# A change to a kernel

A Trainium2 kernel in raw Bass. Each change is traced through the code before it is run; then its result is given, and at the end why.

## The inputs

From the reference program:

~~~python
D_MODEL = 1024
BATCH = 1
SEQ = 256
DEPTH = 2
N_MEM = 256
D_MIX = D_MODEL
CONV_HEADS = 4
CONV_DIM = D_MIX // 4
CONV_WIDTH = 3
REC_HEADS = 4
REC_DIM = D_MIX // 2
REC_HEAD_DIM = REC_DIM // REC_HEADS
REC_EXPAND = 128
REC_FDIM = REC_HEADS * REC_EXPAND
CHUNK = 64
POOL_DIM = D_MIX - CONV_DIM - REC_DIM
POOL_WINDOWS = (2, 4, 8, 16)
POOL_GROUP = POOL_DIM // len(POOL_WINDOWS)
D_IN = 3 * CONV_DIM + 2 * REC_FDIM + 2 * REC_DIM + POOL_DIM
CA_HEADS = 4
CA_HEAD_DIM = D_MODEL // CA_HEADS
D_FF = 2816
ALPHA = (2.0 * DEPTH) ** 0.25
BETA = (8.0 * DEPTH) ** -0.25
LN_EPS = 1e-5
RMS_EPS = 1e-6
DEPTH_2 = 1
PLE_DIM = 256
LRU_WIDTH = D_MODEL
LRU_BLOCKS = 8
LRU_BLOCK = LRU_WIDTH // LRU_BLOCKS
CONV_WIDTH_2 = 4
LRU_C = 8.0
LRU_A_MIN = 0.9
LRU_A_MAX = 0.999
GLA_HEADS = 4
GLA_DK = D_MODEL // 2 // GLA_HEADS
GLA_DV = D_MODEL // GLA_HEADS
GLA_RANK = 16
GLA_TAU = 16.0
GLA_CHUNK = 64
N_EXPERTS = 32
TOP_K = 4
D_FF_2 = D_MODEL
SWIGLU_LIMIT = 7.0
SWIGLU_ALPHA = 1.702
def setup_inputs(seed=0):
    out = dict(first_inputs(seed))
    for name, value in second_inputs(seed + 1).items():
        if name != "x":
            out[name + "_2"] = value
    return out
def setup_inputs(seed=0):
    import zlib
    import numpy as np
    out = dict(_drawn_inputs(seed))
    spreads = {}
    factors = {'rec_norm_g': 4.74,
     'pool_scale': 3.691,
     'ln2_g_2': 8.66,
     'ln2_b_2': 8.146,
     'w_ple_gate_2': 23.656,
     'b_ple_gate_2': 200.0,
     'p_2': 5.97,
     'w_ple_2': 5.932}
    for name, (base, spread) in spreads.items():
        noise = np.random.default_rng([zlib.crc32(name.encode()), seed]).standard_normal(out[name].shape)
        drawn = base * np.exp(spread * noise) if base else spread * noise
        out[name] = __import__('jax').numpy.asarray(drawn.astype(out[name].dtype))
    for name, factor in factors.items():
        out[name] = (out[name] * factor).astype(out[name].dtype)
    return out
~~~

## The kernel

This version passes the check below. Parts that the changes do not touch are left out, as marked.

~~~python
from contextlib import ExitStack, contextmanager
import numpy as np
import concourse.bass as bass
from concourse import mybir
F32 = mybir.dt.float32
F32R = mybir.dt.float32r
U8 = mybir.dt.uint8
ALU = mybir.AluOpType
ACT = mybir.ActivationFunctionType
AX = mybir.AxisListType
P = 128
T = 256
TT = T // P
D = 1024
DT = D // P
# ... lines 16 to 19 left out
RING = 12
SLOT = 2048
# ... lines 22 to 26 left out
EXPERTS = 32
TOPK = 4
LIMIT = 7.0
CAP = 64
SIG_ALPHA = 1.702
# ... lines 32 to 37 left out
Q, K, PR, SU, FQ, FK, AA, AX_, V, Y = 0, 1024, 2048, 3072, 4096, 5120, 6144, 7168, 7680, 9728
MEMT, KT, VM, CC, UP = 11776, 13824, 15872, 17920, 18432
PU, SA, SB, PM, TC = 8704, 18948, 19492, 20036, 20548
XC, XA, R, IG, TH = 11776, 13824, 13824, 15904, 17952
WORK = 20804
# ... lines 43 to 49 stand in the diff
    def __init__(self):
        self.place, self.per = {}, {}
        self.old_place, self.old_per = None, None
        self.slots = {}
        self.iters = {}
# ... lines 55 to 57 left out
class Line:
    def __init__(self, book, sem, key, unit=1):
        self.book, self.sem, self.key, self.unit = book, sem, key, unit
        self.n, self.loops = 0, []
    def add(self, name):
        self.n += 1
        assert (self.key, name) not in self.book.place, (self.key, name)
        self.book.place[self.key, name] = (self.n, tuple(self.loops))
        return self.sem
    def at(self, name, plus=0, **iters):
        if self.book.old_place is None:
            return 1
        n, loops = self.book.old_place[self.key, name]
        v = plus + n
        for loop in loops:
            per = self.book.old_per[self.key, loop]
            it = iters[loop] if loop in iters else self.book.iters[loop]
            if per and not (isinstance(it, int) and it == 0):
                v = v + it * per
        return v * self.unit
@contextmanager
def counted(book, eng, name, n, lines, also=None):
    start = [ln.n for ln in lines]
    for ln in lines:
        ln.loops.append(name)
    with eng.Fori(0, n) as it:
        book.iters[name] = it
        if also:
            book.iters[also] = it
        yield it
    del book.iters[name]
    for ln, s in zip(lines, start):
        ln.loops.pop()
        ln.book.per[ln.key, name] = ln.n - s
        ln.n = s + (ln.n - s) * n
class Fork:
    def __init__(self, book, eng, name, lines):
        self.book, self.eng, self.name, self.lines = book, eng, name, lines
# ... lines 96 to 130 left out
def program(nc, book, a):
    book.iters = {}
    with ExitStack() as ctx:
        def sb(name, shape, dt=F32):
            return ctx.enter_context(nc.sbuf_tensor(name, shape, dt))
        def line(name, unit=1):
            return Line(book, ctx.enter_context(nc.semaphore(name)), name, unit)
        with nc.sbuf_tensor("ring", [P, RING, SLOT], F32) as ring, nc.sbuf_tensor("work", [P, WORK], F32) as work:
            pass
        ring_halves = [sb(f"ring_halves{i}", [P, SLOT], F32R) for i in range(RING)]
        work_halves, at = {}, 0
# ... lines 142 to 148 left out
        hn = sb("hn", [P, TT, D])
        hT = sb("hT", [P, DT, T])
        ident = sb("ident", [P, P])
# ... lines 152 to 165 left out
        epsc = sb("epsc", [P, 3])
        smax = sb("smax", [P, HEADS, TT])
# ... lines 168 to 175 stand in the diff
        dve_done = line("dve_done")
        pool_done = line("pool_done")
        hi_done = line("hi_done")
        lo_done = line("lo_done")
        sel_ready = line("sel_ready")
        h_ready = line("h_ready")
        x_in = [line(f"x_in{t}", 16) for t in range(TT)]
        lnp_in = line("lnp_in", 16)
# ... lines 184 to 189 stand in the diff
        order = split_order()
        place_of = {name: n for n, name in enumerate(order)}
        def w(off, size, shape=None, **kw):
            v = work[:, off:off + size]
            return v.rearrange(shape, **kw) if shape else v
# ... lines 195 to 218 left out
        def t_bank(tag, t):
            first = 4 + 2 * t if tag[0] == "B" else 2 * t if tag[0] != 1 else 2 - 2 * t
# ... lines 221 to 233 left out
        def tail_of(tag):
# ... lines 235 to 238 left out
            return ["w2o1", "w2o2", "w2o3"]
        def before_ln(tag):
# ... lines 241 to 246 stand in the diff
        def plain(eng):
            eng.sem_inc(passed, 1)
        block = ctx.enter_context(nc.Block())
        @block.sync
        def _(sp):
            xin = a["x"].rearrange("a (t p) n -> p (a t) n", p=P)
            sp.dma_start(ident[:], a["c_ident"]).then_inc(x_in[0].add("ident"), 16)
            for t in range(TT):
                sp.dma_start(h[:, t, :], xin[:, t, :]).then_inc(x_in[t].add("x"), 16)
            pos, size = [0], [WH]
            def load(name, src, shape, part=P, **kw):
# ... lines 258 to 265 left out
                dst = ring[0:part, s, 0:n]
                if shape:
                    dst = dst.rearrange(shape, **kw)
                sp.wait_ge(used[s].sem, used[s].at(name))
                sp.dma_start(dst, src).then_inc(loaded[s].sem, 16)
            def load_pair(name, second, src):
                s = pos[0] % RING
                pos[0] += 2
                loaded[s].add(name)
                for x, i in ((name, s), (second, s + 1)):
                    used[i].add(x)
                    slot_of[x] = i
# ... lines 278 to 283 stand in the diff
                return wt.rearrange("(k p) n -> p k n", p=P)[:, k0:k0 + n, :]
            def ln_params(tag, g, b, i=0):
                at = LNP[tag[0]]
                sp.wait_ge(h_ready.sem, h_ready.at(("h", before_ln(tag))))
                if tag[0] == "B":
                    sp.wait_ge(dve_done.sem, dve_done.at("rows"))
# ... lines 290 to 292 left out
            def params():
                sp.dma_start(cnt[:], a["c_cnt"]).then_inc(prm.add("cnt"), 16)
                sp.dma_start(brout[:], a["b_router_2"]).then_inc(prm.add("brout"), 16)
                def row(name, b, at):
                    src = a[name]
# ... lines 298 to 311 left out
                sp.wait_ge(dve_done.sem, dve_done.at("zeros"))
                pool_w = a["pool_w"].rearrange("l g c d -> c (l g) d")
                for L in range(LAYERS):
                    for g in range(4):
                        lo = 64 * (g % 2)
                        sp.dma_start(wpool[lo:lo + 64, L, g // 2, lo:lo + 64], pool_w[:, L * 4 + g, :])\
                            .then_inc(prm.add("all" if (L, g) == (LAYERS - 1, 3) else ("wpool", L, g)), 16)
            lng, lnb = (a[x].rearrange("l j n -> (l j) n") for x in ("ln_g", "ln_b"))
            def ffn(tag, wg, wu, wd):
# ... lines 321 to 324 left out
                def gate(c):
# ... lines 326 to 328 left out
                def down(c):
                    load((tag, "down", c), d[:, L, 2 * c:2 * c + 2, :], "p (k n) -> p k n", k=2)
                gate(0)
                up(0)
                if tag[0] == "f2":
                    sp.wait_ge(pe_full.sem, pe_full.at(("sc", 3, L)))
# ... lines 335 to 351 left out
            for L in range(LAYERS):
# ... lines 353 to 375 left out
                sp.wait_ge(pe_full.sem, pe_full.at(("ms", "r", 1, L)))
# ... lines 377 to 408 left out
            sp.wait_ge(dve_done.sem, dve_done.at("scan"))
            ln_params(("A",), a["ln1_g_2"], a["ln1_b_2"])
            sp.dma_start(w(ROUTER, 256, "p (k n) -> p k n", k=4),
                         a["w_router_2"].rearrange("a (k p r) n -> p (a k) (r n)", p=P, r=2))\
# ... lines 413 to 420 stand in the diff
            wout2 = a["w_out_2"].rearrange("a k n -> (a k) n")
            for j in range(4):
                load(f"w2o{j}", rows(wout2, 2 * j), "p (k n) -> p k n", k=2)
            wup = a["w_up_2"].rearrange("a e (k p r) n -> p (a e) k (r n)", p=P, r=2)
            wdn = a["w_down_2"].rearrange("a e (j p r) n -> p (a e) j (r n)", p=P, r=4)
            sp.wait_ge(pe_full.sem, pe_full.at(("O", "g", 3)))
            sp.dma_start(w(PTOK, 512, "p (t n) -> p t n", t=TT),
                         a["p_2"].rearrange("l a (t p) n -> p (l a t) n", p=P)).then_inc(ple_in.add("ptok"), 16)
            sp.dma_start(w(V, 2048, "p (k n) -> p k n", k=2), rows(a["w_ple_2"].rearrange("a k n -> (a k) n"), 0))\
# ... lines 430 to 440 stand in the diff
            for j in range(4):
                load(f"pg{j}", rows(wpg, 2 * j), "p (k n) -> p k n", k=2)
            out = a["out"].rearrange("a (t p) n -> p (a t) n", p=P)
            for t in range(TT):
                for half in range(2):
                    c = slice(half * 512, half * 512 + 512)
                    sp.wait_ge(dve_done.sem, dve_done.at(("out", t, half)))
                    sp.dma_start(out[:, t, c], h[:, t, c]).then_inc(out_done.add((t, half)), 16)
# ... lines 449 to 455 stand in the diff
            def open_bank(b, name):
                emptied[b].add(name)
                pe.wait_ge(emptied[b].sem, emptied[b].at(name))
            def evacuated(b, name):
                pe.wait_ge(emptied[b].sem, emptied[b].at(name, 1))
            def arrived(name, plus=0):
                s = slot_of[name]
                pe.wait_ge(loaded[s].sem, loaded[s].at(name, plus))
                return s
            def release(mm, name):
                mm.then_inc(used[slot_of[name]].sem, 1)
            def full(mm, name):
                mm.then_inc(pe_full.add(name), 1)
# ... lines 469 to 503 left out
            def transposes(tag, t, src):
# ... lines 505 to 507 left out
                for k in range(DT):
                    if tag != ("x",) and k == 0:
                        pe.wait_ge(dve_done.sem, dve_done.at(("hn half", tag, t)))
# ... lines 511 to 516 left out
                pe.wait_ge(dve_done.sem, dve_done.at(("hn", tag, t)))
# ... lines 518 to 566 left out
            def ffn(tag, before, after):
# ... lines 568 to 574 left out
                def gate_up(c):
                    by_columns((tag, "gate", c), 2 * (c % 2))
                    by_columns((tag, "up", c), 2 * (c % 2) + 1)
# ... lines 578 to 601 left out
                        pe.wait_ge(prm.sem, prm.at("all"))
# ... lines 603 to 716 left out
            def cross_attention(L):
# ... lines 718 to 736 left out
                def weighted(hd, turned_bank, bank):
# ... lines 738 to 740 left out
                    for dd in range(2):
                        for mt in range(2):
                            c0 = hd * 256 + dd * P
# ... lines 744 to 811 left out
            for j in range(2):
                open_bank(2 + j, ("zg", j))
                for kk in range(2):
                    c0 = (2 * j + kk) * P
# ... lines 816 to 906 left out
            pe.wait_ge(tables.sem, tables.at("all"))
# ... lines 908 to 929 left out
            pe.wait_ge(dve_done.sem, dve_done.at("gates"))
            for t in range(TT):
                mm = pe.transpose(ps[0:32, 1, t * P:t * P + P], work[:, GATES + t * 32:GATES + t * 32 + 32], ident[:])
# ... lines 933 to 938 stand in the diff
                        mm = pe.matmul(ps[:, 4 + 2 * t + half, :], work[0:32, GT + t * P:GT + t * P + P],
                                       work[0:32, BDOWN + half * 512:BDOWN + half * 512 + 512], start=True, stop=True)
                full(mm, ("bd", branch))
            def open_acc(name):
                for b in range(4, 8):
                    open_bank(b, name)
            def whole_rows(name, lhs, is_first, is_last, here=False):
                s = slot_of[name] if here else arrived(name)
                for kk in range(2):
# ... lines 948 to 954 stand in the diff
                open_bank(2, name)
                for k in range(DT):
                    for t in range(TT):
                        mm = pe.matmul(ps[:, 2, k * CAP:k * CAP + CAP], h[:, t, strip(("A",), k)],
                                       work[:, GS + t * CAP:GS + t * CAP + CAP], start=(t == 0), stop=(t == TT - 1))
                mm.then_inc(pe_full.add(name), 1)
            def combine(name):
                for t in range(TT):
                    for half in range(2):
                        lo = half * CAP
                        mm = pe.matmul(ps[:, 4 + 2 * t + half, :], work[lo:lo + CAP, GGT + t * P:GGT + t * P + P],
                                       work[lo:lo + CAP, YS:YS + 512], start=False, stop=False,
                                       skip_group_check=True)
                    if name == "last":
                        full(mm, (name, t))
                if name != "last":
                    full(mm, name)
            def few():
                pe.wait_ge(h_ready.sem, h_ready.at(("h", ("A",))))
                pe.wait_ge(dve_done.sem, dve_done.at("rows"))
# ... lines 975 to 1064 stand in the diff
                row = arrived("bpg")
                for b in range(4):
                    open_bank(b, ("pg", branch))
                    o = 512 * (b % 2)
                    mm = pe.matmul(ps[:, b, :], ones[0:1, :], ring[0:1, row, o:o + 512], start=True, stop=False)
                mm.then_inc(used[row].sem, 1)
# ... lines 1071 to 1083 left out
            last = ("B",)
# ... lines 1085 to 1109 left out
        def _(act):
            def done(ins, name):
                ins.then_inc(act_done.add(name), 1)
            def mine(name):
                act.wait_ge(act_done.sem, act_done.at(name))
            def copy_out(bank, dst, src=None):
                nc.scalar.copy(dst, ps[:, bank, :] if src is None else src).then_inc(emptied[bank].sem, 1)
            def pe_group(name):
                act.wait_ge(pe_full.sem, pe_full.at(name))
            def bank_empty(b, name):
                act.wait_ge(emptied[b].sem, emptied[b].at(name, 1))
            def high(name):
                s = slot_of[name]
                act.wait_ge(loaded[s].sem, loaded[s].at(name))
# ... lines 1124 to 1290 left out
            def cross_attention(L):
# ... lines 1292 to 1294 left out
                def expo(hd):
                    b = hd % 2
                    act.wait_ge(dve_done.sem, dve_done.at(("nm", hd, L)))
                    for t in range(TT):
                        ins = nc.scalar.activation(work[:, FQ + 512 * b + t * T:FQ + 512 * b + t * T + T],
                                                   ps[:, b, t * T:t * T + T], ACT.Exp, bias=smax[:, hd, t:t + 1],
                                                   scale=1.0 / 16, accum_out=ssum[:, hd, t:t + 1])
                        if t == 1:
                            ins.then_inc(emptied[b].sem, 1)
                def turned(hd, bank):
                    pe_group(("pT", hd, L))
                    copy_out(bank, w(FK + 512 * (hd % 2), 512))
# ... lines 1307 to 1425 left out
            for j in range(4):
# ... lines 1427 to 1431 left out
                nc.scalar.activation(work[:, TH + 512 * (j % 2):TH + 512 * (j % 2) + 512], ps[:, j % 2, :],
                                     ACT.Sigmoid).then_inc(emptied[j % 2].sem, 1)
# ... lines 1434 to 1468 left out
            pe_group("gT")
            nc.scalar.copy(work[0:32, GT:GT + T], ps[0:32, 1, 0:T]).then_inc(emptied[1].sem, 1)
            embedded(1, 1)
# ... lines 1472 to 1499 stand in the diff
            with act.If(n < CAP + 1):
                few()
                fork.end("few", [0])
# ... lines 1503 to 1515 left out
            def gate(t, half):
                b = 2 * t + half
                nc.scalar.activation(w(SGB + 512 * b, 512), ps[:, b, :], ACT.Sigmoid).then_inc(emptied[b].sem, 1)
# ... lines 1519 to 1526 left out
        def _(dve):
            v = nc.vector
            links = [0]
            def done(ins, name):
                ins.then_inc(dve_done.add(name), 1)
            def link(ins):
                links[0] += 1
                name = ("link", links[0])
                ins.then_inc(dve_done.add(name), 1)
                dve.wait_ge(dve_done.sem, dve_done.at(name))
            def mine(name):
                dve.wait_ge(dve_done.sem, dve_done.at(name))
            def pe_group(name):
                dve.wait_ge(pe_full.sem, pe_full.at(name))
            def act_event(name):
                dve.wait_ge(act_done.sem, act_done.at(name))
            def bank_empty(b, name, **iters):
                dve.wait_ge(emptied[b].sem, emptied[b].at(name, 1, **iters))
# ... lines 1545 to 1927 left out
            def best(t):
# ... lines 1929 to 1938 left out
                for j in range(1, TOPK):
                    ins = v.scalar_tensor_tensor(out=chosen, in0=w(IOTA, 32), scalar=w(TOP + 16 * t + 8 + j, 1),
                                                 in1=chosen, op0=ALU.is_equal, op1=ALU.add)
                    if j < TOPK - 1:
                        link(ins)
# ... lines 1944 to 1951 stand in the diff
            dve.wait_ge(lnp_in.sem, lnp_in.at((("A",), 1)))
            done(v.tensor_tensor(h[:, 1, :], hn[:, 1, :], w(LNP["A"], D), ALU.mult), "scaled")
# ... lines 1954 to 1965 left out
            done(v.tensor_tensor(h[:, 1, :], h[:, 1, :], w(LNP["A"] + D, D), ALU.add), "rows")
# ... lines 1967 to 1969 left out
            v.tensor_copy(w(POS, 64), ps[:, 0, 0:64]).then_inc(emptied[0].sem, 1)
            bank_empty(0, "pos")
            mine("gates")
# ... lines 1973 to 1984 stand in the diff
                    ins = v.tensor_scalar(w(GS + t * CAP, CAP), w(IOTA, CAP), pos, chosen, ALU.is_equal, ALU.mult)
# ... lines 1986 to 2050 stand in the diff
            n = dve.value_load(most[0:1, 0:1])
            with dve.If(n < CAP + 1):
                few()
# ... lines 2054 to 2058 left out
            last = ("B",)
# ... lines 2060 to 2078 left out
            dve.wait_ge(h_ready.sem, h_ready.at(("h", ("A",))))
# ... lines 2080 to 2088 left out
            dve.wait_ge(lnp_in.sem, lnp_in.at((last, 1)))
# ... lines 2090 to 2103 left out
        def _(pool):
            g = nc.gpsimd
            def done(ins, name):
                ins.then_inc(pool_done.add(name), 1)
            def link(ins):
                name = ("link", pool_done.n)
                ins.then_inc(pool_done.add(name), 1)
                pool.wait_ge(pool_done.sem, pool_done.at(name))
            def residual(tag):
# ... lines 2113 to 2116 left out
                for t in range(1 if tag[0] == "A" else TT):
                    pool.wait_ge(dve_done.sem, dve_done.at(("hn", tag, t)))
                    link(g.tensor_tensor(h[:, t, :], hn[:, t, :], w(at, D), ALU.mult))
                    ins = g.tensor_tensor(h[:, t, :], h[:, t, :], w(at + D, D), ALU.add)
                    if t == 1 or tag[0] == "A":
                        ins.then_inc(h_ready.add(("h", tag)), 1)
                pool.wait_ge(h_ready.sem, h_ready.at(("h", tag)))
            pool.wait_ge(x_in[0].sem, x_in[0].at("x"))
            pool.wait_ge(x_in[1].sem, x_in[1].at("x"))
            pool.sem_inc(h_ready.add(("h", ("x",))), 1)
# ... lines 2127 to 2162 left out
            gob = hn[:].rearrange("p t n -> p (t n)")
            for j in range(4):
                pool.wait_ge(emptied[j % 2].sem, emptied[j % 2].at(f"mb{j}", 1))
# ... lines 2166 to 2177 stand in the diff
        'pool_scale', 'w_out', 'ca_q', 'ca_k', 'ca_v', 'ca_o', 'ffn2_gate', 'ffn2_up', 'ffn2_down', 'ln_g', 'ln_b',
        'p_2', 'w_in_2', 'conv_w_2', 'conv_b_2', 'lru_w_r_2', 'lru_b_r_2', 'lru_w_i_2', 'lru_b_i_2', 'lru_lambda_2',
# ... lines 2180 to 2194 left out
def kernel(**inputs):
# ... lines 2196 to 2199 left out
    book = Book()
# ... lines 2201 to 2209 left out
~~~

## The check

Each version is built for the chip and then run in the instruction-level simulator with its race detector on. The run must end, and the outputs must be finite and agree with the reference within bounds. A version can fail by a data race, a semaphore race, a deadlock, NaN or inf, wrong values, a read of memory that it has not written, or a refusal by the build. The simulator fills memory that was never written with NaN and refuses most reads of bytes that still belong to an earlier tile.

## Change 1, to the kernel above

~~~diff
--- before.py
+++ after.py
@@ -43,7 +43,8 @@
 HDH, HDL, MEMH = Q, PR, MEMT
 WH, XH, XL, ML = 6, 9, 10, 11
 LNP = {0: KT, 1: PR, 2: KT, 3: IG, "A": IG, "B": IG}
-BDOWN, BUPROWS, ROUTER, BEFORE = R + 1024, TH + 1024, 20000, 20256
+BDOWN, BUPROWS, ROUTER, BEFORE = 5120, TH + 1024, 20000, 20256
+EXTRA = (XC, R, 1024, Y)
 PTOK, PTURN, PLE = AA, AA + 512, TH
 FIRST_PAIR = WH
 class Book:
@@ -168,8 +169,8 @@
         ssum = sb("ssum", [P, HEADS, TT])
         brout = sb("brout", [1, 32])
         ps = ctx.enter_context(nc.psum_tensor("ps", [P, 8, 512], F32))
-        loaded = [line(f"loaded{s}", 16) for s in range(RING)]
-        used = [line(f"used{s}") for s in range(RING)]
+        loaded = [line(f"loaded{s}", 16) for s in range(RING + len(EXTRA))]
+        used = [line(f"used{s}") for s in range(RING + len(EXTRA))]
         emptied = [line(f"emptied{b}") for b in range(8)]
         pe_full = line("pe_full")
         act_done = line("act_done")
@@ -184,6 +185,7 @@
         prm = line("param_loads", 16)
         tables = line("tables", 16)
         ple_in = line("ple_in", 16)
+        bias_in = line("bias_in", 16)
         out_done = line("out_done", 16)
         passed = ctx.enter_context(nc.semaphore("passed"))
         slot_of = book.slots
@@ -241,6 +243,15 @@
             n, L = tag if len(tag) == 2 else (tag[0], 0)
             return {0: ("x",) if L == 0 else (3, L - 1), 1: (0, L), 2: (1, L), 3: (2, L), "A": (3, LAYERS - 1),
                     "B": ("A",)}[n]
+        def cell(s):
+            return ring[:, s, :] if s < RING else w(EXTRA[s - RING], SLOT)
+        def weight(ph, what, i):
+            return ("moe first" if ph == "first" else "moe", what, i)
+        @contextmanager
+        def last_expert():
+            book.iters["e"] = EXPERTS - 2
+            yield
+            del book.iters["e"]
         def slot_used(eng, name, plus=0, **iters):
             s = slot_of[name]
             eng.wait_ge(used[s].sem, used[s].at(name, plus + 1, **iters))
@@ -278,6 +289,16 @@
                     sp.wait_ge(used[i].sem, used[i].at(x))
                     plain(sp)
                 sp.dma_start(ring[:, s:s + 2, :].rearrange("p s n -> p (s n)"), src).then_inc(loaded[s].sem, 16)
+            def load_extra(name, second, s, src):
+                loaded[s].add(name)
+                for x, i in ((name, s), (second, s + 1)):
+                    used[i].add(x)
+                    slot_of[x] = i
+                    sp.wait_ge(used[i].sem, used[i].at(x))
+                    plain(sp)
+                lo, step = EXTRA[s - RING], EXTRA[s - RING + 1] - EXTRA[s - RING]
+                dst = w(lo, 2 * step, "p (s n) -> p s n", s=2)[:, :, 0:SLOT]
+                sp.dma_start(dst, src.rearrange("p (s n) -> p s n", s=2)).then_inc(loaded[s].sem, 16)
             def columns(wt, c0):
                 return wt.rearrange("(k p) n -> p k n", p=P)[:, :, c0:c0 + CH]
             def rows(wt, k0, n=2):
@@ -413,8 +434,6 @@
                 .then_inc(tables.add("router"), 16)
             sp.dma_start(w(BEFORE, 256), a["c_moe"].rearrange("p a n -> p (a n)")).then_inc(tables.add("before"), 16)
             sp.dma_start(w(BUPROWS, 512), a["b_up_2"].rearrange("a e (j n) -> (a e j) n", n=512))\
-                .then_inc(tables.add("bup"), 16)
-            sp.dma_start(work[0:32, BDOWN:BDOWN + 1024], a["b_down_2"].rearrange("a e n -> (a e) n"))\
                 .then_inc(tables.add("all"), 16)
             for j in range(4):
                 cols2(f"ma{j}", 5136 + CH * j)
@@ -430,11 +449,19 @@
                 .then_inc(ple_in.add("wple"), 16)
             slot_used(sp, "ma3")
             pos[0], size[0] = FIRST_PAIR, RING
-            with counted(book, sp, "e", EXPERTS, loaded + used) as e:
+            for k in range(0, DT, 2):
+                load_pair(weight("first", "u", k), weight("first", "u", k + 1), wup[:, 0, k // 2, :])
+            sp.wait_ge(dve_done.sem, dve_done.at(("y", "g", 3)))
+            sp.dma_start(work[0:32, BDOWN:BDOWN + 1024], a["b_down_2"].rearrange("a e n -> (a e) n"))\
+                .then_inc(bias_in.add("bdown"), 16)
+            load_extra(weight("first", "d", 0), weight("first", "d", 1), RING, wdn[:, 0, 0, :])
+            slot_used(sp, "w2o3")
+            load_extra(weight("first", "d", 2), weight("first", "d", 3), RING + 2, wdn[:, 0, 1, :])
+            with counted(book, sp, "e", EXPERTS - 1, loaded + used) as e:
                 for k in range(0, DT, 2):
-                    load_pair(("moe", "u", k), ("moe", "u", k + 1), wup[:, e, k // 2, :])
+                    load_pair(("moe", "u", k), ("moe", "u", k + 1), wup[:, e + 1, k // 2, :])
                 for j in range(0, 4, 2):
-                    load_pair(("moe", "d", j), ("moe", "d", j + 1), wdn[:, e, j // 2, :])
+                    load_pair(("moe", "d", j), ("moe", "d", j + 1), wdn[:, e + 1, j // 2, :])
             ln_params(("B",), a["ln2_g_2"], a["ln2_b_2"])
             load("bpg", a["b_ple_gate_2"], None, part=1)
             wpg = a["w_ple_gate_2"].rearrange("a k n -> (a k) n")
@@ -449,7 +476,7 @@
             sp.wait_ge(out_done.sem, 64)
         @block.tensor
         def _(pe):
-            for s in range(RING):
+            for s in range(RING + len(EXTRA)):
                 pe.sem_inc(used[s].sem, 1)
             for b in range(8):
                 pe.sem_inc(emptied[b].sem, 1)
@@ -933,6 +960,7 @@
             full(mm, "gT")
             def expert_biases(branch):
                 evacuated(1, "gT")
+                pe.wait_ge(bias_in.sem, bias_in.at("bdown"))
                 for t in range(TT):
                     for half in range(2):
                         open_bank(4 + 2 * t + half, ("bd", branch))
@@ -948,7 +976,7 @@
                     for t in range(TT):
                         for half in range(2):
                             mm = pe.matmul(ps[:, 4 + 2 * t + half, :], lhs(kk, t),
-                                           ring[:, s, kk * D + half * 512:kk * D + half * 512 + 512],
+                                           cell(s)[:, kk * D + half * 512:kk * D + half * 512 + 512],
                                            start=(is_first and kk == 0), stop=(is_last and kk == 1))
                 mm.then_inc(used[s].sem, 1)
             def gather(name):
@@ -975,90 +1003,108 @@
                 pe.wait_ge(sel_ready.sem, sel_ready.at("sel0"))
                 gather("xg0")
                 expert_biases("few")
-                with counted(book, pe, "few", EXPERTS, emptied + [pe_full], "e") as e:
-                    def gate_up():
+                def gate_up(ph):
+                    for x in range(2):
+                        open_bank(x, (ph, "gu", x))
+                    copied = (ph, "GT") if ph == "last" else (ph, "xg")
+                    pe.wait_ge(emptied[2].sem, emptied[2].at(copied))
+                    for k in range(DT):
+                        name = weight(ph, "u", k)
+                        s = arrived(name) if k % 2 == 0 else slot_of[name]
                         for x in range(2):
-                            open_bank(x, ("gu", x))
-                        pe.wait_ge(emptied[2].sem, emptied[2].at("xg"))
-                        for k in range(DT):
-                            s = arrived(("moe", "u", k)) if k % 2 == 0 else slot_of["moe", "u", k]
-                            for x in range(2):
-                                for lo, c0 in ((0, 0), (CAP, D)):
-                                    mm = pe.matmul(ps[lo:lo + CAP, x, :],
-                                                   work[:, XG + k * CAP:XG + k * CAP + CAP],
-                                                   ring[:, s, c0 + 512 * x:c0 + 512 * x + 512],
-                                                   start=(k == 0), stop=(k == DT - 1))
-                                if k == DT - 1 and x == 0:
-                                    mm.then_inc(pe_full.add(("gu", 0)), 1)
-                            mm.then_inc(used[s].sem, 1)
-                    def turned(x):
-                        pe.wait_ge(emptied[x].sem, emptied[x].at(("gu", x), 1))
-                        emptied[x].add(("gut", x))
-                        for f in range(4):
-                            mm = pe.transpose(ps[:, x, f * P:f * P + P],
-                                              work[:, bass.ds(GUT + 512 * x + f, P, step=4)], ident[:])
-                        mm.then_inc(pe_full.add(("gut", x)), 1)
-                    gate_up()
-                    turned(0)
-                    pe.wait_ge(sel_ready.sem, sel_ready.at("sel"))
-                    gather("xg")
-                    turned(1)
-                    combine("back")
-                    open_bank(2, "GT")
+                            for lo, c0 in ((0, 0), (CAP, D)):
+                                mm = pe.matmul(ps[lo:lo + CAP, x, :],
+                                               work[:, XG + k * CAP:XG + k * CAP + CAP],
+                                               cell(s)[:, c0 + 512 * x:c0 + 512 * x + 512],
+                                               start=(k == 0), stop=(k == DT - 1))
+                            if k == DT - 1 and x == 0:
+                                full(mm, (ph, "gu", 0))
+                        mm.then_inc(used[s].sem, 1)
+                def turned(ph, x):
+                    pe.wait_ge(emptied[x].sem, emptied[x].at((ph, "gu", x), 1))
+                    emptied[x].add((ph, "gut", x))
+                    for f in range(4):
+                        mm = pe.transpose(ps[:, x, f * P:f * P + P],
+                                          work[:, bass.ds(GUT + 512 * x + f, P, step=4)], ident[:])
+                    full(mm, (ph, "gut", x))
+                def gates_turned(ph):
+                    open_bank(2, (ph, "GT"))
                     for t in range(TT):
                         mm = pe.transpose(ps[:, 2, t * P:t * P + P], work[:, GG + t * P:GG + t * P + P], ident[:])
-                    mm.then_inc(pe_full.add("GT"), 1)
-                    open_bank(3, "y")
+                    full(mm, (ph, "GT"))
+                def down(ph):
+                    open_bank(3, (ph, "y"))
                     for j in range(4):
                         if j % 2 == 0:
-                            pe.wait_ge(dve_done.sem, dve_done.at(("few", j // 2)))
-                        s = arrived(("moe", "d", j)) if j % 2 == 0 else slot_of["moe", "d", j]
+                            pe.wait_ge(dve_done.sem, dve_done.at((ph, "acts", j // 2)))
+                        name = weight(ph, "d", j)
+                        s = arrived(name) if j % 2 == 0 else slot_of[name]
                         for kk in range(2):
                             f = 2 * j + kk
                             for half in range(2):
                                 mm = pe.matmul(ps[half * CAP:half * CAP + CAP, 3, :],
                                                work[:, ACTS + f * CAP:ACTS + f * CAP + CAP],
-                                               ring[:, s, kk * D + half * 512:kk * D + half * 512 + 512],
+                                               cell(s)[:, kk * D + half * 512:kk * D + half * 512 + 512],
                                                start=(f == 0), stop=(f == DT - 1))
                         mm.then_inc(used[s].sem, 1)
-                pe.wait_ge(emptied[3].sem, emptied[3].at("y", 1, few=EXPERTS - 1))
+                def expert(ph):
+                    gate_up(ph)
+                    turned(ph, 0)
+                    if ph != "last":
+                        pe.wait_ge(sel_ready.sem, sel_ready.at((ph, "sel")))
+                        gather((ph, "xg"))
+                    turned(ph, 1)
+                    if ph != "first":
+                        combine((ph, "back"))
+                    gates_turned(ph)
+                    down(ph)
+                expert("first")
+                with counted(book, pe, "few", EXPERTS - 2, emptied + [pe_full], "e"):
+                    expert("next")
+                with last_expert():
+                    expert("last")
+                evacuated(3, ("last", "y"))
                 combine("last")
             def many():
                 expert_biases("many")
-                with counted(book, pe, "many", EXPERTS, emptied + [pe_full], "e") as e:
-                    def gate_up(j):
-                        for what, bank, c0 in (("g", 2 * (j % 2), 0), ("u", 2 * (j % 2) + 1, D)):
-                            open_bank(bank, ("all", what, j))
-                            for pt in range(2):
-                                o = c0 + 512 * (j // 2) + 2 * (j % 2) + pt
-                                for k in range(DT):
-                                    s = slot_of["moe", "u", k]
-                                    if (j, what, pt, k % 2) == (0, "g", 0, 0):
-                                        arrived(("moe", "u", k))
-                                    mm = pe.matmul(ps[:, bank, pt * T:pt * T + T], ring[:, s, bass.ds(o, P, step=4)], hT[:, k, :],
-                                                   start=(k == 0), stop=(k == DT - 1))
-                                    if (j, what, pt) == (3, "u", 1):
-                                        mm.then_inc(used[s].sem, 1)
-                            if (j, what) != (3, "u"):
-                                mm.then_inc(pe_full.add(("all", what, j)), 1)
-                    def down(j):
-                        pe.wait_ge(dve_done.sem, dve_done.at(("act", j)))
-                        whole_rows(("moe", "d", j), lambda kk, t: work[:, ACTT + (2 * j + kk) * T + t * P:ACTT + (2 * j + kk) * T + t * P + P],
-                                j == 0, j == 3, here=j % 2 == 1)
-                    gate_up(0)
-                    gate_up(1)
-                    open_acc("moe")
-                    down(0)
-                    gate_up(2)
-                    down(1)
-                    gate_up(3)
-                    down(2)
-                    down(3)
+                def gate_up(ph, j):
+                    for what, bank, c0 in (("g", 2 * (j % 2), 0), ("u", 2 * (j % 2) + 1, D)):
+                        open_bank(bank, (ph, "all", what, j))
+                        for pt in range(2):
+                            o = c0 + 512 * (j // 2) + 2 * (j % 2) + pt
+                            for k in range(DT):
+                                s = slot_of[weight(ph, "u", k)]
+                                if (j, what, pt, k % 2) == (0, "g", 0, 0):
+                                    arrived(weight(ph, "u", k))
+                                mm = pe.matmul(ps[:, bank, pt * T:pt * T + T], cell(s)[:, bass.ds(o, P, step=4)],
+                                               hT[:, k, :], start=(k == 0), stop=(k == DT - 1))
+                                if (j, what, pt) == (3, "u", 1):
+                                    mm.then_inc(used[s].sem, 1)
+                        if (j, what) != (3, "u"):
+                            full(mm, (ph, "all", what, j))
+                def down(ph, j):
+                    pe.wait_ge(dve_done.sem, dve_done.at((ph, "act", j)))
+                    whole_rows(weight(ph, "d", j),
+                               lambda kk, t: work[:, ACTT + (2 * j + kk) * T + t * P:ACTT + (2 * j + kk) * T + t * P + P],
+                               j == 0, j == 3, here=j % 2 == 1)
+                def expert(ph):
+                    gate_up(ph, 0)
+                    gate_up(ph, 1)
+                    open_acc((ph, "moe"))
+                    down(ph, 0)
+                    gate_up(ph, 2)
+                    down(ph, 1)
+                    gate_up(ph, 3)
+                    down(ph, 2)
+                    down(ph, 3)
+                expert("first")
+                with counted(book, pe, "many", EXPERTS - 1, emptied + [pe_full], "e"):
+                    expert("next")
                 for t in range(TT):
                     for half in range(2):
                         b = 4 + 2 * t + half
                         open_bank(b, "summed")
-                        mm = pe.matmul(ps[:, b, :], ident[:], work[:, MACC + 512 * (b - 4):MACC + 512 * (b - 4) + 512],
+                        mm = pe.matmul(ps[:, b, :], ident[:], hn[:, t, half * 512:half * 512 + 512],
                                        start=True, stop=True)
                     full(mm, ("summed", t))
             def gate_biases(branch):
@@ -1472,28 +1518,35 @@
             def few():
                 pe_group("xg0")
                 copy_out(2, w(XG, 512))
-                with counted(book, act, "few", EXPERTS, [act_done], "e") as e:
-                    pe_group(("gu", 0))
+                def expert(ph):
+                    pe_group((ph, "gu", 0))
                     copy_out(0, w(GUT, 512))
-                    slot_used(act, ("moe", "u", DT - 1))
+                    slot_used(act, weight(ph, "u", DT - 1))
                     copy_out(1, w(GUT + 512, 512))
-                    pe_group("xg")
-                    copy_out(2, w(XG, 512))
+                    if ph != "last":
+                        pe_group((ph, "xg"))
+                        copy_out(2, w(XG, 512))
                     for x in range(2):
-                        act.wait_ge(dve_done.sem, dve_done.at(("gh", x)))
+                        act.wait_ge(dve_done.sem, dve_done.at((ph, "gh", x)))
                         done(nc.scalar.activation(w(SG + 256 * x, 256), w(GH + 256 * x, 256), ACT.Sigmoid,
-                                                  scale=SIG_ALPHA), ("sig", x))
-                    pe_group("GT")
+                                                  scale=SIG_ALPHA), (ph, "sig", x))
+                    pe_group((ph, "GT"))
                     nc.scalar.copy(w(GGT, 256), ps[:, 2, 0:256]).then_inc(emptied[2].sem, 1)
-                    slot_used(act, ("moe", "d", 3))
+                    slot_used(act, weight(ph, "d", 3))
                     copy_out(3, w(YS, 512))
+                expert("first")
+                with counted(book, act, "few", EXPERTS - 2, [act_done], "e"):
+                    expert("next")
+                with last_expert():
+                    expert("last")
             def many():
-                with counted(book, act, "many", EXPERTS, [act_done], "e") as e:
+                def expert(ph):
                     for j in range(4):
-                        act.wait_ge(emptied[2 * (j % 2)].sem, emptied[2 * (j % 2)].at(("all", "g", j), 1))
-                        done(nc.scalar.activation(work[:, SG + 512 * (j % 2):SG + 512 * (j % 2) + 512],
-                                                  work[:, GH + 512 * (j % 2):GH + 512 * (j % 2) + 512],
-                                                  ACT.Sigmoid, scale=SIG_ALPHA), ("sg", j))
+                        act.wait_ge(emptied[2 * (j % 2)].sem, emptied[2 * (j % 2)].at((ph, "all", "g", j), 1))
+                        done(nc.scalar.activation(w(SG, 512), w(GH, 512), ACT.Sigmoid, scale=SIG_ALPHA), (ph, "sg", j))
+                expert("first")
+                with counted(book, act, "many", EXPERTS - 1, [act_done], "e"):
+                    expert("next")
             act.wait_ge(dve_done.sem, dve_done.at("most"))
             fork = Fork(book, act, "experts", [act_done])
             n = act.value_load(most[0:1, 0:1])
@@ -1944,8 +1997,6 @@
                 return ins
             def first_half():
                 dve.wait_ge(tables.sem, tables.at("all"))
-                v.memset(w(GGT, 256), 0.0)
-                done(v.memset(w(YS, 512), 0.0), "clear")
             ln(("A",), ("ln1_g_2", "ln1_b_2"), 0, ALPHA2, first_half)
             link(best(0))
             mine(("hn", ("A",), 1))
@@ -1973,12 +2024,13 @@
             bank_empty(3, "bup")
             def biases_out():
                 for b in range(4, 8):
-                    v.tensor_copy(work[:, MACC + 512 * (b - 4):MACC + 512 * (b - 4) + 512], ps[:, b, :])\
-                        .then_inc(emptied[b].sem, 1)
+                    t, half = (b - 4) // 2, b % 2
+                    v.tensor_copy(hn[:, t, half * 512:half * 512 + 512], ps[:, b, :]).then_inc(emptied[b].sem, 1)
                 link(v.memset(small[:, 63:64], 0.0))
+            def at_expert(i, at, n=1):
+                return work[:, bass.ds(i + at, n)] if not isinstance(i, int) else work[:, at + i:at + i + n]
             def of_expert(i, o):
-                return [work[:, bass.ds(i + (at + 32 * o), 1)] if not isinstance(i, int)
-                        else work[:, at + 32 * o + i:at + 32 * o + i + 1] for at in (POS, CHOSEN, GATES)]
+                return [at_expert(i, at + 32 * o) for at in (POS, CHOSEN, GATES)]
             def select(i, name):
                 for t in range(TT):
                     pos, chosen, _ = of_expert(i, t)
@@ -1986,65 +2038,77 @@
                 ins.then_inc(sel_ready.add(name), 1)
             def few():
                 select(0, "sel0")
-                with counted(book, dve, "few", EXPERTS, [dve_done, sel_ready], "e") as e:
-                    dve.wait_ge(pe_full.sem, pe_full.at(("gut", 0), -1))
+                def expert(ph, e):
+                    dve.wait_ge(pe_full.sem, pe_full.at((ph, "gut", 0), -1))
                     for t in range(TT):
                         pos, _, gate = of_expert(e, t)
                         v.tensor_scalar(w(GG + t * P, P), w(IOTA, P), pos, gate, ALU.is_equal, ALU.mult)
-                    select(e + 1, "sel")
+                    if ph != "last":
+                        select(e + 1, (ph, "sel"))
                     for x in range(2):
-                        pe_group(("gut", x))
-                        bg, bu = (work[:, bass.ds(e * 16 + (BUP + o + 4 * x), 4)].rearrange("p (f o) -> p f o", o=1)
+                        pe_group((ph, "gut", x))
+                        bg, bu = (at_expert(e * 16, BUP + o + 4 * x, 4).rearrange("p (f o) -> p f o", o=1)
                                   .broadcast_to([P, 4, CAP]) for o in (0, 8))
                         gh, uh = (w(o + 256 * x, 256) for o in (GH, UH))
                         tiles = lambda ap: ap.rearrange("p (f c) -> p f c", f=4)
                         gu = ps[:, x, :].rearrange("p (f c) -> p f c", f=4)
                         link(v.tensor_tensor(tiles(gh), gu[:, :, 0:CAP], bg, ALU.add))
-                        done(v.tensor_scalar(gh, gh, LIMIT, None, ALU.min), ("gh", x))
+                        done(v.tensor_scalar(gh, gh, LIMIT, None, ALU.min), (ph, "gh", x))
                         v.tensor_tensor(tiles(uh), gu[:, :, CAP:P], bu, ALU.add).then_inc(emptied[x].sem, 1)
-                        bank_empty(x, ("gut", x))
+                        bank_empty(x, (ph, "gut", x))
                         link(v.tensor_scalar(uh, uh, LIMIT, -LIMIT, ALU.min, ALU.max))
                         link(v.scalar_tensor_tensor(out=uh, in0=uh, scalar=1.0, in1=gh, op0=ALU.add, op1=ALU.mult))
-                        dve.wait_ge(act_done.sem, act_done.at(("sig", x)))
-                        done(v.tensor_tensor(w(ACTS + 256 * x, 256), uh, w(SG + 256 * x, 256), ALU.mult), ("few", x))
+                        dve.wait_ge(act_done.sem, act_done.at((ph, "sig", x)))
+                        done(v.tensor_tensor(w(ACTS + 256 * x, 256), uh, w(SG + 256 * x, 256), ALU.mult),
+                             (ph, "acts", x))
+                expert("first", 0)
+                with counted(book, dve, "few", EXPERTS - 2, [dve_done, sel_ready], "e") as e:
+                    expert("next", e + 1)
+                with last_expert():
+                    expert("last", EXPERTS - 1)
                 pe_group(("last", 0))
             def many():
                 pe_group(("bd", "many"))
+                dve.wait_ge(h_ready.sem, h_ready.at(("h", ("A",))))
+                mine("rows")
                 biases_out()
-                with counted(book, dve, "many", EXPERTS, [dve_done], "e") as e:
-                    def swish(j):
-                        g, b = 2 * (j % 2), 512 * (j % 2)
-                        pe_group(("all", "g", j))
-                        for kk in range(2):
-                            ins = v.tensor_scalar(work[:, GH + b + kk * T:GH + b + kk * T + T], ps[:, g, kk * T:kk * T + T],
-                                                  work[:, bass.ds(e * 16 + (BUP + 2 * j + kk), 1)], LIMIT, ALU.add, ALU.min)
-                        ins.then_inc(emptied[g].sem, 1)
-                        if j < 3:
-                            pe_group(("all", "u", j))
-                        else:
-                            slot_used(dve, ("moe", "u", DT - 1))
-                        for kk in range(2):
-                            ins = v.tensor_scalar(work[:, UH + b + kk * T:UH + b + kk * T + T], ps[:, g + 1, kk * T:kk * T + T],
-                                                  work[:, bass.ds(e * 16 + (BUP + 8 + 2 * j + kk), 1)], LIMIT, ALU.add, ALU.min)
-                        ins.then_inc(emptied[g + 1].sem, 1)
-                        bank_empty(g + 1, ("all", "u", j))
-                        uh, gh, sg = (work[:, o + b:o + b + 512] for o in (UH, GH, SG))
-                        link(v.tensor_scalar(uh, uh, -LIMIT, 1.0, ALU.max, ALU.add))
-                        bank_empty(g, ("all", "g", j))
-                        link(v.tensor_tensor(uh, uh, gh, ALU.mult))
-                        dve.wait_ge(act_done.sem, act_done.at(("sg", j)))
-                        done(v.tensor_tensor(work[:, ACTT + 512 * j:ACTT + 512 * j + 512], uh, sg, ALU.mult), ("act", j))
+                def swish(ph, e, j):
+                    g = 2 * (j % 2)
+                    gh, uh, sg = (w(o, 512) for o in (GH, UH, SG))
+                    pe_group((ph, "all", "g", j))
+                    for kk in range(2):
+                        ins = v.tensor_scalar(gh[:, kk * T:kk * T + T], ps[:, g, kk * T:kk * T + T],
+                                              at_expert(e * 16, BUP + 2 * j + kk), LIMIT, ALU.add, ALU.min)
+                    ins.then_inc(emptied[g].sem, 1)
+                    if j < 3:
+                        pe_group((ph, "all", "u", j))
+                    else:
+                        slot_used(dve, weight(ph, "u", DT - 1))
+                    for kk in range(2):
+                        ins = v.tensor_scalar(uh[:, kk * T:kk * T + T], ps[:, g + 1, kk * T:kk * T + T],
+                                              at_expert(e * 16, BUP + 8 + 2 * j + kk), LIMIT, ALU.add, ALU.min)
+                    ins.then_inc(emptied[g + 1].sem, 1)
+                    bank_empty(g + 1, (ph, "all", "u", j))
+                    link(v.tensor_scalar(uh, uh, -LIMIT, 1.0, ALU.max, ALU.add))
+                    bank_empty(g, (ph, "all", "g", j))
+                    link(v.tensor_tensor(uh, uh, gh, ALU.mult))
+                    dve.wait_ge(act_done.sem, act_done.at((ph, "sg", j)))
+                    done(v.tensor_tensor(work[:, ACTT + 512 * j:ACTT + 512 * j + 512], uh, sg, ALU.mult), (ph, "act", j))
+                def expert(ph, e):
                     for j in range(4):
-                        swish(j)
-                    slot_used(dve, ("moe", "d", 3))
+                        swish(ph, e, j)
+                    slot_used(dve, weight(ph, "d", 3))
                     for t in range(TT):
                         for half in range(2):
                             b = 4 + 2 * t + half
-                            x = work[:, MACC + t * D + half * 512:MACC + t * D + half * 512 + 512]
-                            v.scalar_tensor_tensor(out=x, in0=ps[:, b, :], scalar=work[:, bass.ds(e + (GATES + 32 * t), 1)],
+                            x = hn[:, t, half * 512:half * 512 + 512]
+                            v.scalar_tensor_tensor(out=x, in0=ps[:, b, :], scalar=at_expert(e, GATES + 32 * t),
                                                    in1=x, op0=ALU.mult, op1=ALU.add).then_inc(emptied[b].sem, 1)
                     for b in range(4, 8):
-                        bank_empty(b, "moe")
+                        bank_empty(b, (ph, "moe"))
+                expert("first", 0)
+                with counted(book, dve, "many", EXPERTS - 1, [dve_done], "e") as e:
+                    expert("next", e + 1)
                 done(v.memset(small[:, 63:64], 0.0), "sums")
                 pe_group(("summed", 0))
             fork = Fork(book, dve, "experts", [dve_done])
@@ -2166,12 +2230,11 @@
                 x = gob[:, 512 * j:512 * j + 512]
                 done(g.tensor_tensor(x, x, work[:, TH + 512 * (j % 2):TH + 512 * (j % 2) + 512], ALU.mult), ("mb", j))
             residual(("A",))
-LOGIT, CHOSEN, GATES, GT, POS, GS, GG, TOP = 0, 64, 128, 192, 448, 640, 768, 1024
+LOGIT, CHOSEN, GATES, GT, POS, GS, GG, TOP = 0, 64, 128, 192, 448, 640, 768, 20512
 IOTA = BEFORE + P
 BUP, GGT, XG, YS, ACTS = 3072, 3584, 4096, 4608, 5120
-GH, UH, SG = 6144, 7168, 8192
-ACTT, MACC = 9728, 11776
-SGB = MACC
+GH, UH, SG = 6144, 6656, 7168
+ACTT, SGB = 7680, 11776
 GUT = ACTT
 _SHAPES = {}
 _INS = ['x', 'mem', 'ffn1_gate', 'ffn1_up', 'ffn1_down', 'w_in', 'conv_w', 'rec_lb', 'rec_norm_g', 'pool_w',
~~~

### Trace

1. Hunks in order.
 - Constants: `BDOWN` moves from 14848 to 5120. `EXTRA` names four cells in `work` at 11776, 13824, 1024 and 9728.
 - `loaded` and `used` grow by 4 lines each; `bias_in` is new.
 - New helpers: `cell`, `weight`, `last_expert`, `load_extra`.
 - Sync: the b_down load leaves `tables`, expert 0 is loaded ahead of the loop, and the loop has 31 trips.
 - PE: `expert_biases` waits on `bias_in`. `few` is peeled first/next/last, `many` first/next, and `summed` reads `hn`.
 - ACT: the same peeling, with one GH/SG buffer in `many`.
 - DVE: the zeroing of GGT and YS goes. Peeling, `at_expert`, and the sum kept in `hn` come in.
 - Offsets: `TOP` 20512, `UH` 6656, `SG` 7168, `ACTT`=`GUT` 7680, `SGB` 11776.

2. Ring slots. `pos[0]` starts at 6. The first expert's u pairs take slots 6-7, 8-9, 10-11 and 0-1, so `pos` becomes 14. A loop trip takes 12 slots from 14%12=2: u in 2..9, d in 10, 11, 0, 1. Twelve per trip returns to slot 2, so `slot_of` holds on every trip. No pair straddles slot 11. After the build `pos` is 26, so `bpg` lands in slot 2 instead of 6 and is found through `arrived("bpg")`. This closes.

3. Extra cells. With s=12, lo=11776 and step=2048, `w(11776, 4096)` splits into 11776..13824 and 13824..15872. With s=14, lo=1024 and step=8704, the range 1024..18432 split in two and cut to 2048 gives 1024..3072 and 9728..11776. These equal `cell(12..15)`. The source row is 4096 values, split 2 by 2048. PE sets `used[12..15]` to 1 through the enlarged `range(RING + len(EXTRA))`. Each extra wait is for value 1 and each load raises its `loaded` by 16. `loaded[13]` and `loaded[15]` are never awaited, since j=1 and j=3 use `slot_of[name]` or `here`.

4. Iteration counts. The sync loop has e=0..30 and loads expert e+1, at most 31. In `few`, "next" runs 30 trips with e=0..29, matching sync trips 0..29. "last" sets `book.iters["e"] = EXPERTS - 2`, which is 30, the final sync trip. In `many`, "next" has 31 trips, again 0..30. The "moe first" names carry no loop, so no iterator enters their values. DVE passes 0, then e+1, then 31 as expert; `select(e + 1, ...)` yields 1, then 2..31, and is skipped in "last". Offsets stay within 32 columns. No off-by-one remains.

5. Bank 2 in `few`. The uses are xg0, first xg, first GT, then 30 times (xg, GT), then last GT. `gate_up("first")` waits for the use before first xg, that is xg0 copied. "next" waits for the preceding GT copied, which is after the XG copy on ACT. "last" has no xg, so `copied` is `("last", "GT")`, whose predecessor is the thirtieth GT. This matches.

6. Does the removed zeroing leave NaN for a combine? The cleared GGT and YS served the old first `combine("back")`. Now `if ph != "first": combine((ph, "back"))` omits that call. Before the second expert's combine, ACT has written GGT in full (256 columns) and YS in full (512). PE's `turned(ph, 1)` waits for `copy_out(1, w(GUT + 512, 512))`, later on ACT than the YS copy; the Trainium skill's PSUM page calls ScalarE's queue strict FIFO. The final call follows `evacuated(3, ("last", "y"))`, so all 32 experts are combined once.

7. DVE's `pe_full.at((ph, "gut", 0), -1)` is still the value of `(ph, "gu", 0)`, because `gu` directly precedes `gut` in every phase. At that value the previous GT transposes and the previous gather are behind, so GG and GS may be rewritten. In "first" the preceding gather is xg0. This closes.

8. BDOWN at 5120..6144 against ACTS at 5120..5632. PE reads BDOWN in `expert_biases` before any `gate_up`, while DVE writes ACTS only after `(first, gut)`. The matmuls complete in program order, so the read is over. Its write is covered by `bias_in`, one DMA of 16. `tables` now ends on the bup load, named "all", so "all" still covers the three remaining loads.

9. `TOP`: BEFORE ends at 20256+256=20512. The printed reads reach TOP+16+8+3, below TC=20548 and WORK=20804. It had to leave 1024, which is now cell 14.

10. GUT and ACTT now lie on V (7680..9728), where w_ple_2 was loaded. Could a write hit it early? ACT runs `embedded(1, 1)` before the fork, and the first GUT write also waits for the experts' `gu`. In `many` the first ACTT write waits for the experts' gate matmuls. The PE lines of the embedding are left out; if they precede the fork, as ACT's position suggests, the reads are done.

11. Are the extra cells free at load time? The first pair and BDOWN wait for `("y", "g", 3)`; the second pair also waits for `slot_used(sp, "w2o3")`, past PE's reads for the output projection. The old code already loaded into 14848..15872 after "scan", which supports the upper half of R being dead. The last readers of XC, of 5120..6144 and of 1024..3072 are in left-out lines, so this stays an unproved point. Nothing printed reads these ranges later except SGB, written by ACT after the gate matmuls, by which time PE has left the experts.

12. The sum in `hn`, `many` only. Before `biases_out`, DVE waits `h_ready` (Pool has read row 0) and `mine("rows")` (its own row 1 is formed), and `("bd", "many")` puts PE past earlier reads. Later experts update `hn` in place, with `bank_empty(b, (ph, "moe"))` between. `summed` opens each bank only after the update that incremented it, so its `hn` half is complete. `("summed", 0)` precedes the next norm.

13. Single GH/UH/SG buffers in `many`. DVE rewrites GH for j+1 after waiting `(ph, "sg", j)`, so ACT's read is over. ACT rewrites SG for j+1 after DVE's later write of GH has incremented the bank, behind DVE's product reading SG; VectorE's queue is strict FIFO. The ranges 6144, 6656, 7168 and 7680 do not overlap.

14. Deadlock or duplicate names? Sync's new waits depend on work whose loads were issued earlier. Phase tags keep names distinct within each key. `few` raises `pe_full` twice fewer (no first "back", no last "xg") and bank 2 once fewer. `Fork`'s balancing code is left out; the printed waits take their counts from the book. Operands keep legal memories: PE reads SBUF, and no GpSimd or DMA touches PSUM.

15. Weighing. No fault is established. The riskiest new access is the DMA into cells 14 and 15 (1024..3072 and 9728..11776), closed as far as printed by `slot_used(sp, "w2o3")` and the move of `TOP`. The XC and 5120 loads behind `("y", "g", 3)` come next; if a hidden reader remains, a data race is the likeliest failure. The forecast is a pass.

Verdict before the run: it passes the check (chance of passing: 77 in 100).

### Result

The version failed with a data race.

~~~text
RaceCondition: Single-core race (core 0)
READ(work) without proper synchronization with prior op WRITE(work) which is DVE instruction #1386, but this READ is only synchronized with DVE instructions through #1385.
Prior Instruction I-15111 : DVE TensorScalarPtr wait:S[pe_full]>=329 out=[dt.float32@work_set+768:[[20804, 128], [1, 128]]] in=[dt.float32@work_set+20384:[[20804, 128], [1, 128]], dt.float32@work_set+479:[[20804, 128], [1, 1]], dt.float32@work_set+159:[[20804, 128], [1, 1]]] op0=AluOpType.is_equal reverse0=False op1=AluOpType.mult reverse1=False apply_transpose=False is_tensor_scalar_addr=False is_scalar_tensor_tensor=False is_tensor_tensor_scan=False negate_second_output=False 
Current Instruction I-11144 :  PE Matmult wait:S[emptied2]>=123 out=[dt.float32@ps_set+1024:[[4096, 128], [1, 128]]] in=[dt.float32@ident_set:[[128, 128], [1, 128]], dt.float32@work_set+768:[[20804, 128], [1, 128]]] start_tensor_calc=True stop_tensor_calc=True is_transpose=True tile_size=(128, 128) tile_position=(0, 0) 
~~~

## Trying a fix

PE transposes `work` at 768, which is `GG`, before it is ordered after DVE's write there. The write takes its scalars at 479 = `POS` + 31 and 159 = `GATES` + 31, so this is `expert("last", EXPERTS - 1)`. In "first" and "next", `select` follows both GG writes on DVE, and PE's wait for `(ph, "sel")` covers them as well as GS. The new `if ph != "last":` lines drop signal and wait together. PE's remaining waits before `gates_turned("last")` are on ACT's copies or older events. The second half, at 896, is equally open. This repair signals the final GG write and makes PE wait. Continuing `sel_ready` keeps the wait at its old place and leaves the counts of `dve_done` unchanged; the gather stays skipped.

~~~diff
--- before.py
+++ after.py
@@ -1051,6 +1051,6 @@
                     gate_up(ph)
                     turned(ph, 0)
+                    pe.wait_ge(sel_ready.sem, sel_ready.at((ph, "sel")))
                     if ph != "last":
-                        pe.wait_ge(sel_ready.sem, sel_ready.at((ph, "sel")))
                         gather((ph, "xg"))
                     turned(ph, 1)
@@ -2043,7 +2043,9 @@
                     for t in range(TT):
                         pos, _, gate = of_expert(e, t)
-                        v.tensor_scalar(w(GG + t * P, P), w(IOTA, P), pos, gate, ALU.is_equal, ALU.mult)
+                        ins = v.tensor_scalar(w(GG + t * P, P), w(IOTA, P), pos, gate, ALU.is_equal, ALU.mult)
                     if ph != "last":
                         select(e + 1, (ph, "sel"))
+                    else:
+                        ins.then_inc(sel_ready.add((ph, "sel")), 1)
                     for x in range(2):
                         pe_group((ph, "gut", x))
~~~

The increment sits on the second GG write, so the wait covers both halves. `sel_ready` counts 1 for "sel0", 1 for "first", 30 for the loop and 1 for "last", hence 33. DVE needs only `("last", "gu", 0)`, which PE raises before waiting, so no deadlock arises. The last combine rests on ACT's copies, and `down` has its own DVE waits. A fault hidden later, in left-out lines or in the `many` branch, is the main risk; a pass is likely. Chance of passing: 86 in 100.

The patched version passed the check.

The pass confirms that the last expert's `GG` writes now precede its transposes; the patched version was not run on a chip. The wait stands before `turned(ph, 1)` and `combine`, earlier than the transposes of `GG` need, so a possible overlap of those two calls with the writes is given up; the peeling stays. The two hunks were tested only together.

## Why change 1 failed

The deciding rule is in the Trainium skill's architecture page: engines run in parallel and synchronize only through semaphores. A bank count or an ACT copy therefore vouches for a DVE write to `GG` only if it is ordered after that write.

Before the change, `select(e + 1, "sel")` and PE's wait on "sel" ran for every expert, so a wait meant for the gather also protected `GG`. A chip could transpose the preceding expert's gates, giving wrong values (not run).

The trace in hindsight. Step 7 holds in what it says, but it is half a check. It asked whether GG and GS "may be rewritten", a write after earlier reads, and wrote "This closes"; the read of the new GG by the transposes was never paired with its write.

Steps 4 and 5 each touched the clue, `is skipped in "last"` and `"last" has no xg`, but checked only indices and bank counts. Listing the waits that vanish with `if ph != "last"` would have shown it: on PE's path to `gates_turned("last")`, none of the waits that remained follows DVE's last GG write, and the `acts` wait comes only in `down`, after the transposes.

Step 14 asked about deadlock, names, counts and operand memories, not about lost waits, and step 15's "No fault is established" inherited the gap, so its forecast of a pass was false. Step 11's "except SGB" also overlooks `ACTS`, which PE's `down` reads at 5120..5632; that did not decide the case. The patched version restores the pair for "last" and leaves the gather out.

To carry over. When a change removes a signal and its wait, as peeling a last iteration does here, list every buffer that pair ordered, including ones it was not named for, and check that each access that remains is still ordered some other way.
